# A change to a kernel

A Trainium2 kernel in raw Bass. Each change is traced through the code before it is run; then its result is given, and at the end why.

## The inputs

From the reference program:

~~~python
D_MODEL = 1024
BATCH = 1
SEQ = 256
DEPTH = 2
NORM_EPS = 1e-6
ROPE_THETA = 500000.0
A_HEADS = 4
A_HEAD_DIM = 64
A_WIDTH = A_HEADS * A_HEAD_DIM
A_DECAY_LORA = 64
A_ICLR_LORA = 64
A_GATE_LORA = 160
A_GN_EPS = 64e-5
A_SIZES = (A_WIDTH, A_WIDTH, A_WIDTH, A_DECAY_LORA, A_ICLR_LORA, A_GATE_LORA)
A_PROJ = sum(A_SIZES)
B_HEADS = 4
B_HEAD_DIM = 64
B_WIDTH = B_HEADS * B_HEAD_DIM
B_ROT_DIM = B_HEAD_DIM // 4
B_PATTERNS = ((128, 1), (512, 4), (2048, 16))
B_BLOCK = 128
B_PROJ = 3 * B_WIDTH
C_HEADS = 4
C_NOPE_DIM = 128
C_ROPE_DIM = 64
C_V_DIM = 128
C_Q_LORA = 256
C_KV_LORA = 128
C_WIDTH = C_HEADS * C_V_DIM
C_Q_BLOCK = 128
C_PROJ = C_Q_LORA + C_KV_LORA + C_ROPE_DIM
MIX_WIDTH = A_WIDTH + B_WIDTH + C_WIDTH
P_TOTAL = A_PROJ + B_PROJ + C_PROJ
D_FF = ((8 * D_MODEL + 767) // 768) * 256
HEAD_DIM = 64
MEM_HEADS = 4
MEM_WIDTH = MEM_HEADS * HEAD_DIM
SB_HEADS = (D_MODEL - MEM_WIDTH) // (2 * HEAD_DIM)
MOBA_HEADS = SB_HEADS
SB_WIDTH = SB_HEADS * HEAD_DIM
def setup_inputs(seed=0):
    out = dict(first_inputs(seed))
    for name, value in second_inputs(seed + 1).items():
        if name != "x":
            out[name + "_2"] = value
    return out
def setup_inputs(seed=0):
    import zlib
    import numpy as np
    out = dict(_drawn_inputs(seed))
    spreads = {}
    factors = {'attn_norm_g': 2.669,
     'a_decay_up': 5.286,
     'a_k_k': 7.391,
     'a_k_a': 5.259,
     'a_ln_w': 6.452,
     'a_ln_b': 5.55,
     'c_q_norm_g': 8.0,
     'c_kv_norm_g': 8.0,
     'final_norm_g': 2.668,
     'norm_g_2': 5.115,
     'mem_norm_g_2': 8.0,
     'final_norm_g_2': 2.797}
    for name, (base, spread) in spreads.items():
        noise = np.random.default_rng([zlib.crc32(name.encode()), seed]).standard_normal(out[name].shape)
        drawn = base * np.exp(spread * noise) if base else spread * noise
        out[name] = __import__('jax').numpy.asarray(drawn.astype(out[name].dtype))
    for name, factor in factors.items():
        out[name] = (out[name] * factor).astype(out[name].dtype)
    return out
~~~

## The kernel

This version passes the check below. Parts that the changes do not touch are left out, as marked.

~~~python
import math
from contextlib import ExitStack
import numpy as np
import concourse.bass as bass
from concourse import mybir
fp32 = mybir.dt.float32
f32r = mybir.dt.float32r
i32 = mybir.dt.int32
ALU = mybir.AluOpType
ACT = mybir.ActivationFunctionType
AX = mybir.AxisListType
T, D, DEPTH, P = 256, 1024, 2, 128
NT = T // P
# ... lines 14 to 16 left out
CHUNK = 2048
# ... lines 18 to 26 left out
T_WA, T_XG, T_MISC, T_CKV, T_K, T_R, T_V, T_CQ, T_BQ, T_BK = 0, 1, 2, 3, 4, 6, 8, 10, 12, 14
MIXED = [T_WA, T_XG, T_MISC] + list(range(T_K, T_V + 2))
# ... lines 29 to 31 left out
S_SBQ, S_SBK, S_MBQ, S_MBK, S_MEQ, S_GATE = 0, 3, 6, 9, 12, 14
# ... lines 33 to 44 left out
    at = 0
# ... lines 46 to 57 left out
        array, at, w = CONSTS[name]
# ... lines 59 to 101 left out
    ch = p % HD
# ... lines 103 to 110 left out
class Chain:
    def __init__(self, K, eng, own):
        self.K, self.eng, self.own = K, eng, own
    def post(self, ins, name=None):
        ins.then_inc(*self.K.up(name or self.own))
    def sync(self, name=None):
        name = name or self.own
        self.eng.wait_ge(self.K.sem(name), self.K.total[name])
    def __call__(self, ins, name=None):
# ... lines 120 to 126 stand in the diff
        hi, lo = K.sb("w_hi", [P, 2, CHUNK], f32r), K.sb("w_lo", [P, 2, CHUNK], f32r)
        self.raw = [raw[:, i, :] for i in range(2)]
        self.split = [(hi[:, i, :], lo[:, i, :]) for i in range(2)]
        self.RAW, self.SPL, self.width = 2, 2, CHUNK // self.PIECES
        self.chunk_in = [K.sem(f"chunk_in{i}") for i in range(self.RAW)]
        self.hi_ready, self.lo_ready, self.chunk_used = K.sem("hi_ready"), K.sem("lo_ready"), K.sem("chunk_used")
        io = K.io
        self.src = ([("w_mix1", 0, i) for i in range(N_MIX1)] + [("w_ffn", 0, i) for i in range(N_FFN)]
# ... lines 135 to 175 stand in the diff
        return self.split[(self.first + i) % self.SPL]
def two(ap):
    return ap.rearrange("p (j t) -> p j t", j=2)
class Kernel:
    def __init__(self, nc, ctx, io):
        self.nc, self.ctx, self.io = nc, ctx, io
# ... lines 182 to 186 left out
        self.st = Stream(self)
        self.SQ = self.sb("squares", [P, 3, 512])
        self.RSALL = self.sb("norm_rs", [P, T + NT])
        self.RSB, self.RS = self.RSALL[:, 0:T], self.RSALL[:, T:T + NT]
        self.cst_sb = {"both": self.sb("consts_both", [P, WIDTH["both"]]), "prm": self.PRMS}
        self.banks = [ctx.enter_context(nc.psum_tensor(f"bank{i}", [P, 512], fp32)) for i in range(8)]
# ... lines 193 to 196 left out
    def sem(self, name):
        if name not in self.sems:
            self.sems[name] = self.ctx.enter_context(self.nc.semaphore(name))
        return self.sems[name]
# ... lines 201 to 203 left out
    def up(self, name, n=1):
        self.total[name] = self.total.get(name, 0) + n
        return self.sem(name), n
    def at(self, name, n):
        return self.sem(name), self.base.get(name, 0) + n
    def cst(self, name):
        array, at, w = CONSTS[name]
        return self.cst_sb[array][:, at:at + w]
    def prm(self, at, n=1):
# ... lines 213 to 215 left out
        self.K, self.nc, self.n, self.chunk, self.gain = K, K.nc, n, chunk, gain
# ... lines 217 to 232 left out
    def hi(self, act, p):
        self.wait_x(act, p)
        for k in (2 * p, 2 * p + 1):
            self.nc.scalar.activation(self.K.HI[:, k, :], self.K.X[:, k, :], ACT.Identity, bias=self.K.cst("zero"),
                                      scale=self.gain[:, k:k + 1]).then_inc(self.K.sem("h_hi"), 1)
    def lo(self, dve, p):
        for k in (2 * p, 2 * p + 1):
            dve.wait_ge(self.K.sem("h_hi"), KT * self.n + k + 1)
            self.nc.vector.scalar_tensor_tensor(self.K.LO[:, k, :], self.K.X[:, k, :], self.gain[:, k:k + 1],
                                                self.K.HI[:, k, :].bitcast(fp32), ALU.mult,
                                                ALU.subtract).then_inc(self.K.sem("h_lo"), 1)
    def squares(self, act, p):
        self.wait_x(act, p)
        if p == 3:
            act.wait_ge(self.K.sem("square_sum"), 4 * self.n + 1)
        self.nc.scalar.activation(two(self.K.SQ[:, (0, 1, 2, 1)[p], :]), self.K.X[:, 2 * p:2 * p + 2, :], ACT.Square,
                                  bias=self.K.cst("zero")).then_inc(self.K.sem("squares"), 1)
    def square_sum(self, dve, p):
        SQ, sem = self.K.SQ, self.K.sem
        dve.wait_ge(sem("squares"), 4 * self.n + p + 1)
        if p > 1:
            dve.wait_ge(sem("square_sum"), 4 * self.n + p - 1)
        self.nc.vector.tensor_tensor(SQ[:, 0, :], SQ[:, 0, :], SQ[:, (0, 1, 2, 1)[p], :],
                                     ALU.add).then_inc(sem("square_sum"), 1)
        if p == 3:
            dve.wait_ge(sem("square_sum"), 4 * self.n + 3)
            self.nc.vector.tensor_tensor(SQ[:, 2, 0:T], SQ[:, 0, 0:T], SQ[:, 0, T:2 * T],
                                         ALU.add).then_inc(sem("square_sum"), 1)
    def spread(self, pe, bank):
        pe.wait_ge(self.K.sem("square_sum"), 4 * self.n + 4)
        total, ones = self.K.SQ[:, 2, 0:T], self.K.cst("ones")
        for t in range(NT):
            self.nc.tensor.matmul(bank[:, T + t:T + t + 1], total[:, t * P:(t + 1) * P], ones[:, 0:1], start=True, stop=True)
        self.nc.tensor.matmul(bank[:, 0:T], ones, total, start=True, stop=True).then_inc(self.K.sem("rms_sum"), 1)
    def root(self, act, bank):
        act.wait_ge(self.K.sem("rms_sum"), self.n + 1)
        self.nc.scalar.activation(self.K.RSALL[:, :], bank[:, 0:T + NT], ACT.Sqrt, scale=1.0 / D,
                                  bias=self.K.cst("eps")).then_inc(self.K.sem("rms"), 1)
# ... lines 271 to 280 left out
    def hi(self, act, p):
        act.wait_ge(self.K.sem("gains"), 1)
        super().hi(act, p)
# ... lines 284 to 292 left out
        SQ2, sem = self.SQ2, self.K.sem
# ... lines 294 to 321 left out
                                  bias=self.K.cst("eps")).then_inc(self.K.sem("second_rms"), 1)
# ... lines 323 to 333 left out
class Attention:
    def __init__(self, K, c, tag, groups, bank):
        self.K, self.groups = K, groups
        self.banks = K.banks[bank:bank + 4]
        self.PR = K.sb("probs_" + tag, [P, NT, 4, T], c=c)
        self.PRS = [self.PR] * len(groups)
        self.PRT = K.sb("probsT_" + tag, [P, 4, 2 * T], c=c)
# ... lines 341 to 351 left out
    def softmax_max(self, dve, ch, g, kt, scale, bias, ts=range(NT)):
        V, nh = self.K.nc.vector, self.groups[g]
# ... lines 354 to 368 left out
    def softmax_exp(self, act, g, kt, ts=range(NT)):
        for t in ts:
            act.wait_ge(*self.K.at("maxes", NT * g + t + 1))
            for x in range(self.groups[g]):
                pr = self.PRS[g][:, t, x, 0:kt[t]]
                last = self.K.nc.scalar.activation(pr, pr, ACT.Exp, bias=self.NM[:, t, x:x + 1],
                                                   accum_out=self.SU[:, t, x:x + 1])
            last.then_inc(*self.K.up("exps"))
    def softmax_div(self, dve, ch, g, kt, ts=range(NT)):
        V, nh = self.K.nc.vector, self.groups[g]
# ... lines 379 to 398 left out
    def copy_T(self, act, g, kt):
        w = kt[0] + kt[1]
        for x in range(self.groups[g]):
            act.wait_ge(*self.K.at("probs_T", self.before(g) + x + 1))
            self.K.nc.scalar.activation(self.PRT[:, x, 0:w], self.banks[x][:, 0:w],
                                        ACT.Copy).then_inc(*self.K.up("probs_T_sb"))
    def values(self, pe, g, kt, value, out):
        pe.wait_ge(*self.K.at("probs_T_sb", self.before(g + 1)))
        q1 = 0 if kt[0] == T else P
        for x in range(self.groups[g]):
            o = out(x)
            self.K.nc.tensor.matmul(o[:, 0:T], value(x, 0), self.PRT[:, x, 0:T], start=True, stop=False)
            last = self.K.nc.tensor.matmul(o[:, q1:T], value(x, 1), self.PRT[:, x, T:2 * T - q1],
                                           start=False, stop=True)
# ... lines 413 to 457 stand in the diff
    V, S, TE, G = nc.vector, nc.scalar, nc.tensor, nc.gpsimd
    HI, LO, RT = K.HI, K.LO, first["rope_tables"]
    N = N_MIX1
    SML = first["small_w"]
# ... lines 462 to 465 left out
    MHI, MLO = first["mixed_hi"], first["mixed_lo"]
# ... lines 467 to 472 stand in the diff
    KA2 = K.sb("half_ka", [P, 2, 2], c=c)
# ... lines 474 to 477 left out
    CUM, TZ, TA, GG = flat(0), flat(2), two(flat(3)), two(flat(4))
# ... lines 479 to 483 left out
    KD, BD, BON = two(flat(11)), two(flat(12)), two(flat(3))
# ... lines 485 to 491 left out
    att.PRS[1] = RW[:, 5:9, :].rearrange("p t (x n) -> p t x n", x=2).rearrange("p (t y) x n -> p t (y x) n", t=NT)
# ... lines 493 to 505 left out
    CV = K.sb("lat_v", [P, NT, 512], c=c)
    SQ = CV[:, :, :].rearrange("p t c -> p (t c)")[:, 0:768].rearrange("p (j t) -> p j t", j=3)
# ... lines 508 to 522 left out
        dve.wait_ge(sem("pos_in"), 16)
# ... lines 524 to 527 left out
    def rope_angles(dve, ch):
        for part in (c1, c2, c3):
            ch(V.scalar_tensor_tensor(ang[:, :], turns[:, :], -part, ang[:, :], ALU.mult, ALU.add))
        ch.post(V.tensor_scalar(SINS[:, 1, :], ang[:, :], pi, -pi, ALU.min, ALU.max), "angles")
        ch(V.tensor_scalar(turns[:, :], ang[:, :], math.pi / 2, -2 * math.pi, ALU.is_gt, ALU.mult))
        ch(V.scalar_tensor_tensor(r[:, :], ang[:, :], math.pi / 2, turns[:, :], ALU.add, ALU.add))
        ch.post(V.tensor_scalar(SINS[:, 0, :], r[:, :], pi, -pi, ALU.min, ALU.max), "angles")
# ... lines 535 to 589 left out
        pe.wait_ge(sem("consts_in"), 16)
# ... lines 591 to 597 left out
        pe.wait_ge(sem("consts_in"), 16)
# ... lines 599 to 605 left out
    def tokens_pe(pe, n):
# ... lines 607 to 612 left out
        src, bank = ((KD, 7), (BD, 5))[n]
# ... lines 614 to 618 left out
    def grams_pe(pe, t):
        if t == 0:
            pe.wait_ge(*at("a_ready", 2))
# ... lines 622 to 628 stand in the diff
                for hb in range(2):
# ... lines 630 to 752 left out
    rows = lambda x: slice(64 * (x % 2), 64 * (x % 2) + 64)
# ... lines 754 to 760 stand in the diff
        pe.wait_ge(*at("roped", 2))
        if t == 1:
            pe.wait_ge(*at("v_projected", NT))
        att.scores(0, DIL_KT, lambda o, x, t, n: TE.matmul(
            o, QK[rows(x), x // 2, t * P:(t + 1) * P], QK[rows(x), 2 + x // 2, 0:n], start=True, stop=True), (t,))
    def dil_turn_pe(pe):
        pe.wait_ge(*at("lat_sb", 8))
        pe.wait_ge(*at("lat_roped", 2))
        att.transpose(pe, 0, DIL_KT)
    def dil_values_pe(pe):
# ... lines 771 to 784 stand in the diff
        pe.wait_ge(*at("maxes", 1 if n < 2 else 2))
# ... lines 786 to 791 left out
    def lat_dup_pe(pe):
# ... lines 793 to 799 stand in the diff
                             CN[:, 0, :], start=True, stop=True)
# ... lines 801 to 825 left out
    def proj_part(pe, q, p):
        hi, lo = st.slot(q)
# ... lines 828 to 830 left out
        if p == 0 and q == 7:
# ... lines 832 to 838 stand in the diff
                o, w = bank[:, x * T:(x + 1) * T], slice(k * T + x * P, k * T + (x + 1) * P)
# ... lines 840 to 852 left out
    def proj(pe, q, parts=range(4)):
        for p in parts:
            proj_part(pe, q, p)
    def out_part(pe, q, p):
        hi, lo = st.slot(C_IN1 + q)
# ... lines 858 to 872 left out
    def shift(act, q):
# ... lines 874 to 878 left out
        for x, t in enumerate(mixed_tiles(q)):
            S.activation(SHF[:, x, 1:T + 1], PJ[:, t, :], ACT.Identity, bias=cst("zero"),
                         scale=prm(Q_MU, MIXED.index(t))).then_inc(*up("shifted"))
# ... lines 882 to 896 left out
    def kk_squares(act):
        act.wait_ge(*at("mixed", 5))
        for i in range(2):
            S.activation(KKS[:, i, :], PJ[:, T_K + i, :], ACT.Square, scale=prm(Q_KK, i),
                         bias=cst("zero")).then_inc(*up("kk_sq"))
    def kk_raw(act):
        act.wait_ge(*at("tanhs", 4))
        for i in range(2):
            S.activation(T1[:, i, :], TA[:, i, :], ACT.Identity, scale=KA2[:, 0, i:i + 1],
                         bias=KA2[:, 1, i:i + 1]).then_inc(*up("k_factor"))
        for i in range(2):
            S.activation(KK[:, i, :], PJ[:, T_K + i, :], ACT.Identity, scale=prm(Q_KK, i),
# ... lines 909 to 915 stand in the diff
    def decay_queries(act):
        act.wait_ge(*at("decays", 1))
        act.wait_ge(*at("decay_sum", 2))
        S.activation(ER, ER, ACT.Exp, scale=HALF_DECAY, bias=cst("zero")).then_inc(*up("decays"))
        S.activation(EA, EA, ACT.Exp, scale=HALF_DECAY, bias=cst("zero")).then_inc(*up("decays"))
    def decay_between(act):
        act.wait_ge(*at("fx_sum", 1))
        S.activation(FX[:, :, :], FX[:, :, :], ACT.Exp, scale=HALF_DECAY, bias=cst("zero")).then_inc(*up("fx"))
    def kk_root(act):
        act.wait_ge(*at("kk_ss", 1))
        act.wait_ge(*at("decay_sum", 2))
        S.activation(T2[:, :, :], two(banks[3][:, :]), ACT.Sqrt, bias=cst("zero")).then_inc(*up("kk_norm"))
    def gate_scale(act):
        act.wait_ge(*at("gated_bonus", 2))
        for i in range(2):
            S.activation(GG[:, i, :], GG[:, i, :], ACT.Identity, bias=cst("zero"),
                         scale=prm(Q_LW, i)).then_inc(*up("gate_scaled"))
    def tokens_sb(act, n):
        dst, bank = ((VT, 4), (KTT, 7), (BTT, 5), (RHS[:, :, 0, :], 4), (RHS[:, :, 1, :], 5))[n]
        act.wait_ge(*at("tokens_T", n + 1))
# ... lines 936 to 954 stand in the diff
                        each(cst("lev")[:, lv * CL:(lv + 1) * CL], 4), ALU.mult).then_inc(*up("inv_t"))
    def dil_values_sb(act):
        st.used(act, C_IN1)
        for t in range(NT):
            S.activation(DV[:, t, :], banks[4][:, t * T:(t + 1) * T], ACT.Copy,
                         scale=K.RS[:, t:t + 1]).then_inc(*up("v_projected"))
    def solved(act, t):
        act.wait_ge(*at("solve", t + 1))
        S.activation(WU[:, 4 * t:4 * t + 4, :, :], banks[t][:, :].rearrange("p (u e c) -> p u e c", u=4, e=2),
                     ACT.Copy, scale=-1.0).then_inc(*up("solved"))
# ... lines 965 to 992 left out
    def evacuate(dve, q):
        st.used(dve, q + 1)
        V.tensor_tensor(PJ[:, 2 * q:2 * q + 2, :], two(banks[4 + q % 4][:, :]), RSB2,
                        ALU.mult).then_inc(*up("projected"))
# ... lines 997 to 1040 left out
    def bonus(dve, ch):
        dve.wait_ge(*at("rk_sum", 1))
# ... lines 1043 to 1049 stand in the diff
    def grams_mask(dve, t):
# ... lines 1051 to 1071 left out
    def inv_step(dve, lv, t):
        first = 0 if lv < 4 else 1
        xy = XY[:, t, first:2, :, :].rearrange("p e u c -> p (e u) c")
        dve.wait_ge(*at("inv_prod", 2 * lv + t + 1))
        dve.wait_ge(*at("inv_xy", 2 * lv + t + 1))
# ... lines 1077 to 1087 stand in the diff
        dve.wait_ge(sem("rope_in"), 32)
        dve.wait_ge(*at("turned", n + 1))
        rope(PJ[:, a:a + 2, :], banks[5 + n][:, :], 0, QK[:, 2 * n:2 * n + 2, :], ch, "roped")
# ... lines 1091 to 1135 left out
    def ya_lo(dve):
        dve.wait_ge(*at("ya_hi", 1))
        V.tensor_tensor(MLO[:, 0:2, :], YC[:, :, :], MHI[:, 0:2, :].bitcast(fp32), ALU.subtract).then_inc(*up("ya_lo"))
    def yb_lo(dve):
        dve.wait_ge(*at("yb_hi", 1))
        V.tensor_tensor(MLO[:, 2:4, :], two(banks[4][:, :]), MHI[:, 2:4, :].bitcast(fp32),
                        ALU.subtract).then_inc(*up("yb_lo"))
    def yc_lo(dve):
        for i in range(2):
            dve.wait_ge(*at("yc_hi", i + 1))
            V.tensor_tensor(MLO[:, 4 + 2 * i:6 + 2 * i, :], two(banks[4 + i][:, :]),
# ... lines 1147 to 1163 stand in the diff
        if layer == 0:
            rope_copies(sp)
        for i in range(9, N + 2):
# ... lines 1167 to 1177 stand in the diff
        proj(pe, 4)
# ... lines 1179 to 1260 left out
        for q in (2, 3):
            for p in range(4):
# ... lines 1263 to 1272 stand in the diff
        lora_tanh(act)
# ... lines 1274 to 1346 left out
        after.squares(act, 3)
# ... lines 1348 to 1356 stand in the diff
        ch.post(V.tensor_scalar(KA2[:, 1, :], prm(Q_KA, 0, 2), -0.5, 1.0, ALU.mult, ALU.add), "params")
# ... lines 1358 to 1376 stand in the diff
        st.split_lo(dve, 4, 0)
# ... lines 1378 to 1473 left out
    def _(pool):
        pool.wait_ge(*at("xg_tanh", 2))
        G.tensor_scalar(SX[:, :, :], SX[:, :, :], 0.5, 0.5, ALU.mult, ALU.add).then_inc(*up("xg_sig"))
        pool.wait_ge(*at("k2", 1))
        pool.wait_ge(*at("decays", 3))
        G.tensor_tensor(KD[:, :, :], K2[:, :, :], EN[:, :, :], ALU.mult).then_inc(*up("kr_ready"))
        pool.wait_ge(*at("mixed", 7))
        for i in range(2):
            G.tensor_tensor(RD[:, i, :], PJ[:, T_R + i, :], ER[:, i * T:(i + 1) * T],
                            ALU.mult).then_inc(*up("kr_ready"))
def stage_ffn(K, block, c, layer, norm, after, later):
    nc, io, sem, cst, banks, st, up, at = K.nc, K.io, K.sem, K.cst, K.banks, K.st, K.up, K.at
    V, S, TE = nc.vector, nc.scalar, nc.tensor
# ... lines 1487 to 1490 left out
    UPS = K.sb("up", [P, 2, T], c=c)
# ... lines 1492 to 1495 left out
    def proj_part(pe, i, p):
        hi, lo = st.slot(i)
        bank = banks[4 + i % 4]
        if p == 0 and i >= 4:
            pe.wait_ge(*at("up_used" if i % 2 else "gate_used", (i - 4) // 2 + 1))
        if p % 2 == 0:
            st.arrived(pe, i, p // 2)
        for k in (2 * p, 2 * p + 1):
            for x in range(2):
                o, w = bank[:, x * T:(x + 1) * T], slice(k * T + x * P, k * T + (x + 1) * P)
                if i == 0 and x == 0:
                    norm.wait_h(pe, k)
                TE.matmul(o, hi[:, w], HI[:, k, :], start=(k == 0 and x == 0), stop=False)
                TE.matmul(o, hi[:, w], LO[:, k, :], start=False, stop=False)
                last = TE.matmul(o, lo[:, w], HI[:, k, :], start=False, stop=(k == KT - 1 and x == 1))
        if p == 3:
            last.then_inc(st.chunk_used, 1)
    def down_part(pe, i, p):
        hi, lo = st.slot(i)
# ... lines 1515 to 1555 left out
    def _(sp):
        for i in range(2, N + 2):
            st.load(sp, i)
            if i == 5:
                st.used(sp, 1)
                norm.wait_h(sp, KT - 1)
            if layer == 0 and i == 5:
                sp.dma_start(later["small_w"][:, 0:768], io["small"][1][:, 0:768]).then_inc(sem("small_in"), 16)
            if layer == 0 and i == 9:
                sp.dma_start(later["small_w"][:, 768:], io["small"][1][:, 768:]).then_inc(sem("latent_w_in"), 16)
            if layer == 1 and i == 5:
                sp.dma_start(K.cst_sb["second"][:, :], io["consts_second"]).then_inc(sem("second_in"), 16)
            if layer == 1 and i == 8:
                sp.dma_start(later["mem"], io["mem_channels"]).then_inc(sem("mem_in"), 16)
            if layer == 1 and i == 12:
                sp.dma_start(later["mem_tokens"], io["mem"]).then_inc(sem("mem_tokens_in"), 16)
    @block.tensor
    def _(pe):
        for p in range(4):
            proj_part(pe, 0, p)
        for i in range(1, DOWN):
            for p in range(4):
                proj_part(pe, i, p)
            if i == 2:
                norm.spread(pe, banks[0])
        norm.wait_rs(pe)
        for i in range(DOWN, N):
            for p in range(4):
                down_part(pe, i, p)
# ... lines 1585 to 1616 left out
        ch = Chain(K, dve, "dve_step")
# ... lines 1618 to 1652 left out
def stage_mix2(K, block, c, layer, norm, after, second, out):
    nc, io, sem, cst, banks, st, up, at = K.nc, K.io, K.sem, K.cst, K.banks, K.st, K.up, K.at
    V, S, TE = nc.vector, nc.scalar, nc.tensor
    HI, LO, N = K.HI, K.LO, N_MIX2
    Q_MB, Q_V, Q_MEQ, Q_MK, Q_MV, Q_GATE, OUT0 = 3, 6, 9, 10, 11, 12, 16
    MEM, MRS, MSS, MRC, GT = (second[x] for x in ("mem", "mem_rs_row", "mem_ss", "mem_rs", "gates"))
    MEMT = second["mem_tokens"]
    spread = lambda row: row.rearrange("p (j t) -> p j t", j=1).to_broadcast([P, 2, T])
# ... lines 1661 to 1664 left out
    PJ = K.sb("proj2", [P, N_PT2, T], c=c)
    PV = K.sb("proj2_v", [P, 3, NT, 256], c=c)
    att = Attention(K, c, "2", [4, 2, 4], 0)
# ... lines 1668 to 1672 left out
    ZS = K.sb("sb_z", [P, 6, 384], c=c)
    LL = K.sb("sb_l", [P, 6, 384], c=c)
# ... lines 1675 to 1690 left out
        hi, lo = st.slot(q)
# ... lines 1692 to 1715 left out
    def proj(pe, q, parts=range(4)):
        for p in parts:
            proj_part(pe, q, p)
    def out_part(pe, q, p):
        hi, lo = st.slot(OUT0 + q)
# ... lines 1721 to 1739 left out
        elif q >= 2 and p == 1:
            last.then_inc(sem("out_done"), 1)
    def mem_spread(pe):
# ... lines 1743 to 1749 stand in the diff
        if h >= 2:
# ... lines 1751 to 1786 left out
    def stick_exp(act, x):
        act.wait_ge(*at("sb_abs", 3 * x + 3))
        w = slice(3 * x, 3 * x + 3)
        S.activation(LL[:, w, :], LL[:, w, :], ACT.Exp, scale=-1.0, bias=cst("zero")).then_inc(*up("sb_exp"))
    def stick_log(act, x):
        act.wait_ge(*at("sb_exp", x + 1))
        w = slice(3 * x, 3 * x + 3)
        S.activation(LL[:, w, :], LL[:, w, :], ACT.Ln, bias=cst("one")).then_inc(*up("sb_l"))
    def stick_weights(act, h):
        act.wait_ge(*at("sb_arg", h + 1))
        S.activation(LL[:, h, :], LL[:, h, :], ACT.Exp, bias=cst("zero")).then_inc(*up("sb_w"))
    def stick_softplus(dve, ch, x):
# ... lines 1799 to 1805 stand in the diff
        ch.post(V.tensor_tensor(LL[:, h, :], banks[4 + h % 2][:, 0:384], ZS[:, h, :], ALU.add), "sb_arg")
    CAUSAL, FULL = [P, T], [T, T]
    MASK = [cst("causal")[:, P:T], cst("causal")]
    GROUPS = ((0, CAUSAL, MASK), (4, CAUSAL, MASK), (0, FULL, None))
    OUT_BANK = (0, 4, 0)
    def soft_scores(pe, g, t):
        base, kt, _ = GROUPS[g]
# ... lines 1813 to 1819 stand in the diff
# ... lines 1820 to 1836 left out
    def soft_values(pe, g):
        base, kt, _ = GROUPS[g]
# ... lines 1839 to 1865 left out
    def rope(dve, ch, i):
        tab = lambda n: cst(n).rearrange("p (j t) -> p j t", j=1).to_broadcast([P, 2, T])
        dve.wait_ge(*at("turned", i + 1))
        src = PJ[:, S_MBQ + 2 * i:S_MBQ + 2 * i + 2, :]
        ch.post(V.tensor_tensor(R1[:, :, :], src, tab("cos2"), ALU.mult))
        ch(V.tensor_tensor(R2[:, :, :], two(banks[i][:, :]), tab("sin2"), ALU.mult))
        ch(V.tensor_tensor(src, R1[:, :, :], R2[:, :, :], ALU.add), "roped")
# ... lines 1873 to 1879 stand in the diff
        w = slice(2 * p, 2 * p + 2)
        dve.wait_ge(*at("gates", p + 1))
        dve.wait_ge(*at("out_sb", (2, 3, 4, 5)[p]))
        ch(V.tensor_tensor(OUT[:, w, :], OUT[:, w, :], GT[:, w, :], ALU.mult), "gated")
    def gated_hi(act, p):
        act.wait_ge(*at("gated", p + 1))
        S.activation(MHI[:, 2 * p:2 * p + 2, :], OUT[:, 2 * p:2 * p + 2, :], ACT.Copy).then_inc(*up("gated_hi"))
    def gated_lo(dve, p):
        w = slice(2 * p, 2 * p + 2)
        dve.wait_ge(*at("gated_hi", p + 1))
        V.tensor_tensor(MLO[:, w, :], OUT[:, w, :], MHI[:, w, :].bitcast(fp32),
                        ALU.subtract).then_inc(*up("gated_lo"))
    def out_copy(act, bank, tile, n):
        src = bank[:, 0:n * T].rearrange("p (j t) -> p j t", j=n)
# ... lines 1894 to 1901 left out
    def values_sb(act, q):
        st.used(act, q + 1)
        for t in range(NT):
            rs = K.RS if q < Q_MV else MRC
            dst = PV[:, q - Q_V, t, :] if q < Q_MV else MV[:, t, :]
            S.activation(dst, proj_bank(q)[:, t * T:(t + 1) * T], ACT.Copy,
                         scale=rs[:, t:t + 1]).then_inc(*up("v_projected"))
# ... lines 1909 to 1920 stand in the diff
            S.activation(MHI[:, k, :], MEM[:, k, :], ACT.Identity, bias=cst("zero"),
                         scale=g_mem(k)).then_inc(*up("mem_h_hi"))
    def mem_lo(dve, ks):
        for k in ks:
            dve.wait_ge(*at("mem_h_hi", k + 1))
# ... lines 1926 to 1939 stand in the diff
            dst, row = MK[:, :, :], MRS[:, :]
        else:
            tile = 2 * q if q < Q_V else S_MEQ if q == Q_MEQ else S_GATE + 2 * (q - Q_GATE)
            dst, row = PJ[:, tile:tile + 2, :], K.RSB
        V.tensor_tensor(dst, two(proj_bank(q)[:, :]), spread(row), ALU.mult).then_inc(*up("projected"))
    @block.sync
    def _(sp):
        for i in range(2, N + 2):
            st.load(sp, i)
        if layer == 1:
            after.store(sp, out)
    @block.tensor
    def _(pe):
# ... lines 1953 to 2137 left out
        ch = Chain(K, dve, "dve_step")
# ... lines 2139 to 2271 left out
    def hi(self, act, p):
        self.wait_x(act, p)
        for k in (2 * p, 2 * p + 1):
            last = self.nc.scalar.activation(self.scaled[:, k * T:(k + 1) * T], self.K.X[:, k, :], ACT.Identity,
                                             bias=self.K.cst("zero"), scale=self.gain[:, k:k + 1])
        last.then_inc(self.K.sem("scaled"), 1)
# ... lines 2278 to 2285 left out
        pe.wait_ge(self.K.sem("square_sum"), 4 * self.n + 4)
# ... lines 2287 to 2290 left out
    def root(self, act, bank):
        act.wait_ge(self.K.sem("rms_sum"), self.n + 1)
        self.nc.scalar.activation(self.K.RS, bank[:, 0:NT], ACT.Sqrt, scale=1.0 / D,
                                  bias=self.K.cst("eps")).then_inc(self.K.sem("rms"), 1)
# ... lines 2295 to 2320 left out
        K = Kernel(nc, ctx, io)
        GAINS = K.sb("gains", [P, KT])
        block = ctx.enter_context(nc.Block())
        first, second = {}, {}
# ... lines 2325 to 2327 left out
            first["positions"] = K.sb("positions", [P, T], i32, c)[:, :]
# ... lines 2329 to 2332 left out
            K.cst_sb["first"] = K.sb("consts_first", [P, WIDTH["first"]], c=c)
# ... lines 2334 to 2349 left out
            second["gates"] = K.sb("gates", [P, 8, T], c=c)
            second["mem_tokens"] = second["gates"].rearrange("p (t x) c -> p t (x c)", t=NT)
            second["mem_rs_row"] = K.sb("mem_rs_row", [P, T], c=c)
            second["mem_ss"] = K.sb("mem_ss", [P, NT], c=c)
            second["mem_rs"] = K.sb("mem_rs", [P, NT], c=c)
# ... lines 2355 to 2371 left out
    layers, k, _ = w.shape
# ... lines 2373 to 2398 left out
    io = {"w_mix1": flat_chunks(parts)}
    gate, up = (tiles_k(a[n], r(FF)) for n in ("ffn_w_gate", "ffn_w_up"))
# ... lines 2401 to 2411 left out
    first = np.concatenate([columns(p) for p in prm], 2)
# ... lines 2413 to 2449 left out
    io = {n: nc.dram_tensor(f"in_{n}", a.shape, mybir.dt.from_np(a.dtype), kind="ExternalInput").ap()
          for n, a in arrays.items()}
# ... lines 2452 to 2455 left out
~~~

## The check

Each version is built for the chip and then run in the instruction-level simulator with its race detector on. The run must end, and the outputs must be finite and agree with the reference within bounds. A version can fail by a data race, a semaphore race, a deadlock, NaN or inf, wrong values, a read of memory that it has not written, or a refusal by the build. The simulator fills memory that was never written with NaN and refuses most reads of bytes that still belong to an earlier tile.

## Change 1, to the kernel above

~~~diff
--- before.py
+++ after.py
@@ -120,7 +120,7 @@
         self.post(ins, name)
         self.sync(name)
 class Stream:
-    PIECES = 2
+    PIECES, FIRST = 2, 2
     def __init__(self, K):
         self.K, self.nc = K, K.nc
         raw = K.sb("w_raw", [P, 2, CHUNK])
@@ -135,41 +135,67 @@
                     + [("w_mix1", 1, i) for i in range(N_MIX1)] + [("w_ffn", 1, i) for i in range(N_FFN)]
                     + [("w_mix2", n, i) for n in range(DEPTH) for i in range(N_MIX2)])
         self.src = [io[n][layer, i] for n, layer, i in self.src]
-        self.first = 0
+        self.first, self.extra = 0, None
+    def raw_slot(self, g):
+        return self.extra[g - 2] if g in (2, 3) else self.raw[g % self.RAW]
+    def ready(self, g, p):
+        return self.PIECES * (g - self.FIRST) + p + 1
+    def quarter(self, ap, q):
+        return ap[:, q * CHUNK // 4:(q + 1) * CHUNK // 4]
+    def load_quarter(self, sp, g, q):
+        sp.dma_start(self.quarter(self.raw[g], q), self.quarter(self.src[g], q)).then_inc(
+            self.K.sem("quarter_in" if g == q == 0 else f"quarters_in{q}"), 16)
+    def split_quarter_hi(self, act, g, q):
+        if q == 0:
+            act.wait_ge(self.K.sem("quarters_in0" if g else "quarter_in"), 16)
+        else:
+            act.wait_ge(self.K.sem(f"quarters_in{q}"), 32)
+        self.nc.scalar.activation(self.quarter(self.split[g][0], q), self.quarter(self.raw[g], q),
+                                  ACT.Copy).then_inc(self.K.sem("quarter_hi"), 1)
+    def split_quarter_lo(self, dve, g, q):
+        dve.wait_ge(self.K.sem("quarter_hi"), 2 * q + g + 1)
+        hi, lo = (self.quarter(x, q) for x in self.split[g])
+        self.nc.vector.tensor_tensor(lo, self.quarter(self.raw[g], q), hi.bitcast(fp32),
+                                     ALU.subtract).then_inc(self.K.sem("quarter_lo"), 1)
+    def quarter_arrived(self, pe, g, q):
+        pe.wait_ge(self.K.sem("quarter_lo"), 2 * q + g + 1)
     def piece(self, ap, p):
         return ap[:, p * self.width:(p + 1) * self.width]
     def has(self, i):
         return self.first + i < len(self.src)
-    def load_piece(self, sp, i, p):
-        g = self.first + i
-        sp.dma_start(self.piece(self.raw[g % self.RAW], p), self.piece(self.src[g], p)).then_inc(
-            self.K.sem(f"first_piece{p}"), 16)
+    def load_halves(self, sp):
+        for p in range(self.PIECES):
+            sp.dma_start(self.piece(self.raw_slot(2), p), self.piece(self.src[2], p)).then_inc(
+                self.K.sem(f"half_in{p}"), 16)
     def load(self, sp, i):
         g = self.first + i
         if g >= len(self.src):
             return
-        if g >= self.RAW:
-            sp.wait_ge(self.hi_ready, self.PIECES * (g - self.RAW + 1))
-            sp.wait_ge(self.lo_ready, self.PIECES * (g - self.RAW + 1))
-        sp.dma_start(self.raw[g % self.RAW], self.src[g]).then_inc(self.chunk_in[g % self.RAW], 16)
+        if g in (4, 5):
+            sp.wait_ge(self.K.sem("quarter_hi"), g + 3)
+            sp.wait_ge(self.K.sem("quarter_lo"), g + 3)
+        elif g > 5:
+            sp.wait_ge(self.hi_ready, self.ready(g - self.RAW, 1))
+            sp.wait_ge(self.lo_ready, self.ready(g - self.RAW, 1))
+        sp.dma_start(self.raw_slot(g), self.src[g]).then_inc(self.chunk_in[g % self.RAW], 16)
     def split_hi(self, act, i, p):
         g = self.first + i
-        if g == 0:
-            act.wait_ge(self.K.sem(f"first_piece{p}"), 16)
+        if g == 2:
+            act.wait_ge(self.K.sem(f"half_in{p}"), 16)
         elif p == 0:
-            act.wait_ge(self.chunk_in[g % self.RAW], 16 * (g // self.RAW + (1 if g % self.RAW else 0)))
-        if p == 0 and g >= self.SPL:
+            act.wait_ge(self.chunk_in[g % self.RAW], 16 * ((g - 1) // self.RAW))
+        if p == 0:
             act.wait_ge(self.chunk_used, g - self.SPL + 1)
         hi = self.piece(self.split[g % self.SPL][0], p)
-        self.nc.scalar.activation(hi, self.piece(self.raw[g % self.RAW], p), ACT.Copy).then_inc(self.hi_ready, 1)
+        self.nc.scalar.activation(hi, self.piece(self.raw_slot(g), p), ACT.Copy).then_inc(self.hi_ready, 1)
     def split_lo(self, dve, i, p):
         g = self.first + i
-        dve.wait_ge(self.hi_ready, self.PIECES * g + p + 1)
+        dve.wait_ge(self.hi_ready, self.ready(g, p))
         hi, lo = (self.piece(x, p) for x in self.split[g % self.SPL])
-        self.nc.vector.tensor_tensor(lo, self.piece(self.raw[g % self.RAW], p), hi.bitcast(fp32),
+        self.nc.vector.tensor_tensor(lo, self.piece(self.raw_slot(g), p), hi.bitcast(fp32),
                                      ALU.subtract).then_inc(self.lo_ready, 1)
     def arrived(self, pe, i, p):
-        pe.wait_ge(self.lo_ready, self.PIECES * (self.first + i) + p + 1)
+        pe.wait_ge(self.lo_ready, self.ready(self.first + i, p))
     def used(self, eng, i):
         eng.wait_ge(self.chunk_used, self.first + i)
     def slot(self, i):
@@ -413,45 +439,42 @@
         last.then_inc(*self.K.up("values"))
 def stage_start(K, block, norm, gains, first):
     nc, io, sem, st, up, at = K.nc, K.io, K.sem, K.st, K.up, K.at
-    V, S = nc.vector, nc.scalar
+    V, S, TE = nc.vector, nc.scalar, nc.tensor
+    WARM = 7
     @block.sync
     def _(sp):
         sp.dma_start(K.PRMS[:, :], io["prm"]).then_inc(sem("prm_in"), 16)
         x_pair = lambda p: (K.X[:, 2 * p:2 * p + 2, :], io["x_channels"][:, 2 * p:2 * p + 2, :])
-        sp.dma_start(*x_pair(0)).then_inc(sem("x_in0"), 16)
-        st.load_piece(sp, 0, 0)
-        sp.dma_start(*x_pair(1)).then_inc(sem("x_in1"), 16)
-        sp.dma_start(*x_pair(2)).then_inc(sem("x_in2"), 16)
-        st.load_piece(sp, 0, 1)
-        sp.dma_start(*x_pair(3)).then_inc(sem("x_in3"), 16)
-        st.load(sp, 1)
-        sp.dma_start(first["positions"], io["positions"]).then_inc(sem("pos_in"), 16)
+        for q in range(4):
+            sp.dma_start(*x_pair(q)).then_inc(sem(f"x_in{q}"), 16)
+            st.load_quarter(sp, 0, q)
+            st.load_quarter(sp, 1, q)
+    @block.tensor
+    def _(pe):
+        pe.wait_ge(sem("zeros"), 1)
+        for _ in range(WARM):
+            TE.matmul(K.banks[0][:, 0:T], K.RSALL[:, 0:P], K.RSALL[:, 0:T], start=True, stop=True)
     @block.scalar
     def _(act):
+        act.wait_ge(sem("zeros"), 1)
+        S.activation(K.RSALL[:, T:T + 1], K.RSALL[:, 0:1], ACT.Sqrt, bias=K.RSALL[:, 1:2])
         act.wait_ge(sem("prm_in"), 16)
-        norm.hi(act, 0)
-        st.split_hi(act, 0, 0)
-        norm.hi(act, 1)
-        norm.hi(act, 2)
-        st.split_hi(act, 0, 1)
-        norm.squares(act, 0)
-        norm.hi(act, 3)
-        norm.squares(act, 1)
-        norm.squares(act, 2)
-        norm.squares(act, 3)
-        st.split_hi(act, 1, 0)
+        for q in range(4):
+            norm.hi(act, q)
+            st.split_quarter_hi(act, 0, q)
+            st.split_quarter_hi(act, 1, q)
+            if q < 3:
+                norm.squares(act, q)
     @block.vector
     def _(dve):
-        ch = Chain(K, dve, "dve_step")
+        V.memset(K.RSALL[:, :], 0.0).then_inc(sem("zeros"), 1)
         dve.wait_ge(sem("prm_in"), 16)
-        norm.lo(dve, 0)
-        st.split_lo(dve, 0, 0)
-        norm.lo(dve, 1)
-        norm.lo(dve, 2)
-        st.split_lo(dve, 0, 1)
-        norm.lo(dve, 3)
-        norm.square_sum(dve, 1)
-        st.split_lo(dve, 1, 0)
+        for q in range(4):
+            norm.lo(dve, q)
+            st.split_quarter_lo(dve, 0, q)
+            st.split_quarter_lo(dve, 1, q)
+            if q in (1, 2):
+                norm.square_sum(dve, q)
         V.tensor_tensor(gains, K.prm(Q_G1, KT), K.prm(Q2_G, KT), ALU.mult).then_inc(sem("gains"), 1)
 def stage_mix1(K, block, c, layer, norm, after, first):
     nc, io, sem, cst, banks, st, up, at = K.nc, K.io, K.sem, K.cst, K.banks, K.st, K.up, K.at
@@ -467,6 +490,8 @@
     PJ = K.sb("proj", [P, N_PT, T], c=c)
     DV = K.sb("dil_v", [P, NT, 256], c=c)
     att = Attention(K, c, "1", [4, 4], 4)
+    if layer == 0:
+        st.extra = [att.PR.rearrange("p t x n -> p (t x n)"), att.PRT.rearrange("p x n -> p (x n)")]
     SHF = K.sb("shift_part", [P, 2, T + 1], c=c)
     MU1 = K.sb("one_minus_mu", [P, 9], c=c)
     HALF = K.sb("half_prm", [P, 4], c=c)
@@ -622,7 +647,7 @@
             pe.wait_ge(*at("b_ready", 1))
             pe.wait_ge(*at("kr_ready", 3))
         else:
-            pe.wait_ge(*at("gate_out", 1))
+            pe.wait_ge(*at("gates", 1))
             pe.wait_ge(*at("bonus", 1))
         for i in range(2):
             for kb, src in enumerate((KD, BD)):
@@ -754,7 +779,7 @@
     def turn_pe(pe, n):
         pe.wait_ge(*at("projected", 7 + n))
         if n == 0:
-            pe.wait_ge(*at("lat_rms", 2))
+            pe.wait_ge(*at("inner_rms", 2))
         a = (T_BQ, T_BK)[n]
         TE.matmul(banks[5 + n][:, :], cst("rotb"), PJ[:, a:a + 2, :], start=True, stop=True).then_inc(*up("turned"))
     def dil_scores_pe(pe, t):
@@ -771,14 +796,14 @@
         att.values(pe, 0, DIL_KT, lambda x, k: DV[:, k, x * HD:(x + 1) * HD],
                   lambda x: banks[4][rows(x), (x // 2) * T:(x // 2 + 1) * T])
     def lat_squares_pe(pe):
-        pe.wait_ge(*at("lat_sq", 2))
+        pe.wait_ge(*at("inner_squares", 2))
         pe.wait_ge(*at("tokens", 5))
         TE.matmul(banks[5][:, 0:T], cst("ones"), SQ[:, 0, :], start=True, stop=True)
         for t in range(NT):
             for k in range(2):
                 last = TE.matmul(banks[5][:, T + t:T + t + 1], SQ[:, 1 + k, t * P:(t + 1) * P],
                                  cst("ones")[:, 0:1], start=(k == 0), stop=(k == 1))
-        last.then_inc(*up("lat_ss"))
+        last.then_inc(*up("inner_sums"))
     def lat_query_pe(pe, n):
         pe.wait_ge(sem("latent_w_in"), 16 * (layer + 1))
         pe.wait_ge(*at("cq_scaled", 2))
@@ -793,7 +818,7 @@
         pe.wait_ge(*at("maxes", 2))
         TE.matmul(banks[5][:, 0:T], cst("dup"), PJ[:, T_MISC, :], start=True, stop=True).then_inc(*up("lat_out"))
     def lat_key_pe(pe, n):
-        pe.wait_ge(*at("lat_norm", 1))
+        pe.wait_ge(*at("inner_norm", 1))
         pe.wait_ge(*at("lat_sb", n + 1))
         for j in range(2):
             last = TE.matmul(banks[6 + n][:, j * T:(j + 1) * T], WUKV[:, (2 * n + j) * P:(2 * n + j + 1) * P],
@@ -832,7 +857,9 @@
             pe.wait_ge(*at("tokens", 2))
         if p == 0 and q == 8:
             pe.wait_ge(*at("tokens", 4))
-        if p % 2 == 0:
+        if layer == 0 and q < 2:
+            st.quarter_arrived(pe, q, p)
+        elif p % 2 == 0:
             st.arrived(pe, q, p // 2)
         for k in (2 * p, 2 * p + 1):
             for x in range(2):
@@ -909,7 +936,7 @@
                          bias=cst("zero")).then_inc(*up("kk_raw"))
     def gate_out(act):
         act.wait_ge(*at("gate_sum", 1))
-        S.activation(GG[:, :, :], two(banks[2][:, :]), ACT.Copy).then_inc(*up("gate_out"))
+        S.activation(GG[:, :, :], two(banks[2][:, :]), ACT.Copy).then_inc(*up("gates"))
     def decay_keys(act):
         act.wait_ge(*at("decay_sum", 1))
         S.activation(EN[:, :, :], two(ER), ACT.Exp, scale=-HALF_DECAY, bias=cst("zero")).then_inc(*up("decays"))
@@ -936,19 +963,19 @@
         S.activation(dst, chunks(banks[bank][:, :]), ACT.Copy).then_inc(*up("tokens"))
     def lat_squares_key(act):
         act.wait_ge(*at("projected", 2))
-        S.activation(SQ[:, 0, :], PJ[:, T_CKV, :], ACT.Square, bias=cst("zero")).then_inc(*up("lat_sq"))
+        S.activation(SQ[:, 0, :], PJ[:, T_CKV, :], ACT.Square, bias=cst("zero")).then_inc(*up("inner_squares"))
     def lat_squares_query(act):
         act.wait_ge(*at("projected", 6))
-        S.activation(SQ[:, 1:3, :], PJ[:, T_CQ:T_CQ + 2, :], ACT.Square, bias=cst("zero")).then_inc(*up("lat_sq"))
+        S.activation(SQ[:, 1:3, :], PJ[:, T_CQ:T_CQ + 2, :], ACT.Square, bias=cst("zero")).then_inc(*up("inner_squares"))
         for k in range(2):
             S.activation(CN[:, 1 + k, :], PJ[:, T_CQ + k, :], ACT.Identity, bias=cst("zero"),
                          scale=prm(Q_CQ, k)).then_inc(*up("cq_scaled"))
     def lat_root(act):
-        act.wait_ge(*at("lat_ss", 1))
+        act.wait_ge(*at("inner_sums", 1))
         S.activation(R1[:, 0, :], banks[5][:, 0:T], ACT.Sqrt, scale=1.0 / 128,
-                     bias=cst("eps")).then_inc(*up("lat_rms"))
+                     bias=cst("eps")).then_inc(*up("inner_rms"))
         S.activation(RSQ[:, :], banks[5][:, T:T + NT], ACT.Sqrt, scale=1.0 / 256,
-                     bias=cst("eps")).then_inc(*up("lat_rms"))
+                     bias=cst("eps")).then_inc(*up("inner_rms"))
     def inv_t_sb(dve, lv, t):
         dve.wait_ge(*at("t_prod", 2 * lv + t + 1))
         V.tensor_tensor(TI[:, 4 * t:4 * t + 4, :], chunks(banks[t][:, 0:T]),
@@ -1043,7 +1070,7 @@
         dve.wait_ge(*at("mixed", 9))
         ch(V.tensor_tensor(BON[:, :, :], two(banks[3][:, :]), PJ[:, T_V:T_V + 2, :], ALU.mult), "bonus")
     def bonus_gate(dve):
-        dve.wait_ge(*at("gate_out", 1))
+        dve.wait_ge(*at("gates", 1))
         for i in range(2):
             V.scalar_tensor_tensor(BON[:, i, :], BON[:, i, :], prm(Q_LB, i), GG[:, i, :], ALU.add,
                                    ALU.mult).then_inc(*up("gated_bonus"))
@@ -1077,11 +1104,11 @@
         V.tensor_tensor(xy, xy, chunks(banks[2 + t][:, first * T:2 * T]),
                         ALU.subtract).then_inc(*up("inv_xy"))
     def lat_norm(dve, ch):
-        dve.wait_ge(*at("lat_rms", 2))
+        dve.wait_ge(*at("inner_rms", 2))
         ch.post(V.reciprocal(RSQ[:, :], RSQ[:, :]))
         ch(V.reciprocal(R1[:, 0, :], R1[:, 0, :]))
         ch(V.scalar_tensor_tensor(CN[:, 0, :], PJ[:, T_CKV, :], prm(Q_CKV), R1[:, 0, :],
-                                  ALU.mult, ALU.mult), "lat_norm")
+                                  ALU.mult, ALU.mult), "inner_norm")
         ch.post(V.tensor_scalar(RSQ[:, :], RSQ[:, :], LAT_SCALE, None, ALU.mult))
     def dil_rope(dve, ch, n):
         a = (T_BQ, T_BK)[n]
@@ -1147,17 +1174,22 @@
                             MHI[:, 4 + 2 * i:6 + 2 * i, :].bitcast(fp32), ALU.subtract).then_inc(*up("yc_lo"))
     @block.sync
     def _(sp):
-        st.load(sp, 2)
         if layer == 0:
+            st.load_halves(sp)
             sp.dma_start(SML[:, 0:768], io["small"][0][:, 0:768]).then_inc(sem("small_in"), 16)
-            sp.dma_start(K.cst_sb["first"][:, 0:512], io["consts_first"][:, 0:512]).then_inc(sem("within_in"), 16)
+        else:
+            st.load(sp, 2)
         st.load(sp, 3)
         if layer == 0:
-            sp.dma_start(K.cst_sb["both"][:, :], io["consts_both"]).then_inc(sem("consts_in"), 16)
+            sp.dma_start(K.cst_sb["first"][:, 0:512], io["consts_first"][:, 0:512]).then_inc(sem("within_in"), 16)
+            sp.dma_start(first["positions"], io["positions"]).then_inc(sem("pos_in"), 16)
         st.load(sp, 4)
         if layer == 0:
+            sp.dma_start(K.cst_sb["both"][:, :], io["consts_both"]).then_inc(sem("consts_in"), 16)
+        st.load(sp, 5)
+        if layer == 0:
             sp.dma_start(K.cst_sb["first"][:, 512:], io["consts_first"][:, 512:]).then_inc(sem("first_in"), 16)
-        for i in range(5, 9):
+        for i in range(6, 9):
             st.load(sp, i)
             if layer == 0 and i == 6:
                 sp.dma_start(SML[:, 768:N_SMALL], io["small"][0][:, 768:]).then_inc(sem("latent_w_in"), 16)
@@ -1167,11 +1199,18 @@
             st.load(sp, i)
     @block.tensor
     def _(pe):
-        proj(pe, 0)
-        proj(pe, 1, (0, 1))
-        norm.spread(pe, banks[0])
-        proj(pe, 1, (2, 3))
-        proj(pe, 2)
+        if layer == 0:
+            for p in range(4):
+                proj_part(pe, 0, p)
+                proj_part(pe, 1, p)
+            norm.spread(pe, banks[0])
+            proj(pe, 2)
+        else:
+            proj(pe, 0)
+            proj(pe, 1, (0, 1))
+            norm.spread(pe, banks[0])
+            proj(pe, 1, (2, 3))
+            proj(pe, 2)
         lora_pe(pe)
         gate_pe(pe)
         proj(pe, 3)
@@ -1263,10 +1302,16 @@
                 out_part(pe, q, p)
     @block.scalar
     def _(act):
-        st.split_hi(act, 1, 1)
-        norm.root(act, banks[0])
-        st.split_hi(act, 2, 0)
-        st.split_hi(act, 2, 1)
+        if layer == 0:
+            norm.squares(act, 3)
+            st.split_hi(act, 2, 0)
+            norm.root(act, banks[0])
+            st.split_hi(act, 2, 1)
+        else:
+            st.split_hi(act, 1, 1)
+            norm.root(act, banks[0])
+            st.split_hi(act, 2, 0)
+            st.split_hi(act, 2, 1)
         shift(act, 0)
         lat_squares_key(act)
         shift(act, 1)
@@ -1348,9 +1393,12 @@
     @block.vector
     def _(dve):
         ch = Chain(K, dve, "dve_step")
-        st.split_lo(dve, 1, 1)
-        norm.square_sum(dve, 2)
+        if layer:
+            st.split_lo(dve, 1, 1)
+            norm.square_sum(dve, 2)
         norm.square_sum(dve, 3)
+        if layer == 0:
+            st.split_lo(dve, 2, 0)
         ch.post(V.tensor_scalar(MU1[:, :], prm(Q_MU, 0, 9), -1.0, 1.0, ALU.mult, ALU.add), "params")
         ch.post(V.tensor_scalar(HALF[:, :], prm(Q_W0, 0, 4), 0.5, None, ALU.mult), "params")
         ch.post(V.tensor_scalar(KA2[:, 0, :], prm(Q_KA, 0, 2), 0.5, None, ALU.mult), "params")
@@ -1358,19 +1406,22 @@
         ch.post(V.memset(SHF[:, :, 0:1], 0.0), "params")
         ch.sync("params")
         norm.inverse(dve)
-        st.split_lo(dve, 2, 0)
-        evacuate(dve, 0)
-        st.split_lo(dve, 2, 1)
+        if layer:
+            st.split_lo(dve, 2, 0)
+            evacuate(dve, 0)
+            st.split_lo(dve, 2, 1)
+        else:
+            st.split_lo(dve, 2, 1)
+            evacuate(dve, 0)
         evacuate(dve, 1)
         mix(dve, 0)
         mix(dve, 1)
         if layer == 0:
             rope_turns(dve, ch)
+            rope_angles(dve, ch)
         st.split_lo(dve, 3, 0)
         evacuate(dve, 2)
         st.split_lo(dve, 3, 1)
-        if layer == 0:
-            rope_angles(dve, ch)
         mix(dve, 2)
         dve.wait_ge(sem("within_in"), 16)
         decay_scan(dve, ch)
@@ -1743,7 +1794,7 @@
         pe.wait_ge(*at("roped", 1))
         pe.wait_ge(*at("mem_rs_diag", NT))
         TE.matmul(banks[0][:, 0:T], cst("ones"), DG, start=True,
-                  stop=True).then_inc(*up("mem_rs_spread"))
+                  stop=True).then_inc(*up("inner_sums"))
     def stick_scores(pe, h):
         if h == 0:
             projected(pe, 2)
@@ -1799,7 +1850,7 @@
         dve.wait_ge(*at("sb_l", x + 1))
         dve.wait_ge(*at("sb_zm", 3 * x + 3))
         w = slice(3 * x, 3 * x + 3)
-        ch(V.scalar_tensor_tensor(LL[:, w, :], ZS[:, w, :], 0.0, LL[:, w, :], ALU.max, ALU.add), "sb_sp")
+        ch(V.scalar_tensor_tensor(LL[:, w, :], ZS[:, w, :], 0.0, LL[:, w, :], ALU.max, ALU.add))
         ch(V.tensor_tensor(LM[:, w, :], LL[:, w, :], BC("sbneg", 3), ALU.mult), "sb_lom")
     def stick_args(dve, ch, h):
         dve.wait_ge(*at("sb_sum", h + 1))
@@ -1813,7 +1864,7 @@
         if g == 0 and t == 0:
             pe.wait_ge(*at("roped", 3))
         if g == 0 and t == 1 and layer == 0:
-            pe.wait_ge(*at("mem_rs_row", 1))
+            pe.wait_ge(*at("inner_norm", 1))
         if g == 1 and t == 0:
             pe.wait_ge(*at("probs_T_sb", 4))
         if g == 1 and t == 1:
@@ -1873,7 +1924,7 @@
     def gate(act, p):
         projected(act, Q_GATE + p)
         if p == 0 and layer == 0:
-            act.wait_ge(*at("mem_rms", 1))
+            act.wait_ge(*at("inner_rms", 1))
         S.activation(GT[:, 2 * p:2 * p + 2, :], PJ[:, S_GATE + 2 * p:S_GATE + 2 * p + 2, :], ACT.Silu,
                      bias=cst("zero")).then_inc(*up("gates"))
     def gated(dve, ch, p):
@@ -1909,12 +1960,12 @@
     def mem_squares(act, t):
         act.wait_ge(sem("mem_tokens_in"), 16)
         if t:
-            act.wait_ge(*at("mem_squares", t))
+            act.wait_ge(*at("inner_squares", t))
         S.activation(SQUARES, MEMT[:, t, :], ACT.Square, bias=cst("zero"),
-                     accum_out=MSS[:, t:t + 1]).then_inc(*up("mem_squares"))
+                     accum_out=MSS[:, t:t + 1]).then_inc(*up("inner_squares"))
     def mem_root(act):
-        act.wait_ge(*at("mem_squares", NT))
-        S.activation(MRC[:, :], MSS[:, :], ACT.Sqrt, scale=1.0 / D, bias=cst("eps")).then_inc(*up("mem_rms"))
+        act.wait_ge(*at("inner_squares", NT))
+        S.activation(MRC[:, :], MSS[:, :], ACT.Sqrt, scale=1.0 / D, bias=cst("eps")).then_inc(*up("inner_rms"))
     def mem_hi(act, ks):
         act.wait_ge(sem("mem_in"), 16)
         for k in ks:
@@ -1926,14 +1977,14 @@
             V.scalar_tensor_tensor(MLO[:, k, :], MEM[:, k, :], g_mem(k), MHI[:, k, :].bitcast(fp32),
                                    ALU.mult, ALU.subtract).then_inc(*up("mem_h_lo"))
     def mem_diagonal(dve, ch):
-        dve.wait_ge(*at("mem_rms", 1))
-        ch(V.reciprocal(MRC[:, :], MRC[:, :]), "mem_rs")
+        dve.wait_ge(*at("inner_rms", 1))
+        ch(V.reciprocal(MRC[:, :], MRC[:, :]))
         for t in range(NT):
             V.tensor_scalar(DG[:, t * P:(t + 1) * P], cst("ident"), MRC[:, t:t + 1], None,
                             ALU.mult).then_inc(*up("mem_rs_diag"))
     def mem_row(dve, ch):
-        dve.wait_ge(*at("mem_rs_spread", 1))
-        ch(V.tensor_copy(MRS[:, :], banks[0][:, 0:T]), "mem_rs_row")
+        dve.wait_ge(*at("inner_sums", 1))
+        ch(V.tensor_copy(MRS[:, :], banks[0][:, 0:T]), "inner_norm")
     def evacuate(dve, q):
         st.used(dve, q + 1)
         if q == Q_MK:
~~~

### Trace

1. The hunks, in order.
- Stream gains `FIRST`, `extra`, `raw_slot`, `ready` and the quarter methods (`quarter_in`, `quarters_in0..3`, `quarter_hi`, `quarter_lo`). `load_piece` becomes `load_halves` (`half_in0/1`). The counts in `load`, `split_hi`, `split_lo` and `arrived` change.
- stage_start: x pairs and quarters interleaved; a PE warm-up on bank 0; `zeros`; a Sqrt into `RSALL[:, T:T+1]`.
- stage_mix1: `st.extra` over `att.PR` and `att.PRT`.
- `gate_out` becomes `gates`; the lat and mem names become `inner_squares/sums/rms/norm`; `sb_sp` and `mem_rs` fall back to `dve_step`.
- `proj_part`: quarter waits for layer 0, q<2.
- SP, PE, ACT and DVE programs of mix1 reordered for layer 0.

2. Do the quarter counts agree? ACT emits per q: g=0, then g=1, each adding 1 to `quarter_hi`, so (q,g) makes 2q+g+1. First: 1, 2; q=2: 5, 6; last: 7, 8. DVE waits for the same value and emits `quarter_lo` in the same order. PE waits `quarter_lo` 2p+q+1 in `proj_part(q,p)`. Part p reads columns 2p·256 to (2p+2)·256, 512 wide; `quarter` is 2048/4=512. They match.

3. Can a quarter DMA's wait be met by another DMA? (0,0) owns `quarter_in`, (1,0) owns `quarters_in0`, both awaited at 16. For q=1..3 two DMAs share `quarters_in{q}`, and both splits wait for 32, the full sum. The Trainium skill's DMA page warns that partial counts prove nothing when two DMAs in flight share a semaphore; the full sum leaves no partial case.

4. Chunks from 2 on. `ready(g,p)`=2(g-2)+p+1: chunk 2 gives 1, 2; chunk 3 gives 3, 4. No full-chunk split happens before chunk 2 in layer 0: stage_start uses quarters only and mix1 begins with `split_hi(act, 2, 0)`. `chunk_in`: g=3 puts 16 on [1], waits 16·(2//2)=16; g=4 puts 16 on [0], waits 16; g=5 waits 32; g=6 waits 32. Chunk 2 uses `half_in`. All agree.

5. Raw slot reuse. g=4 overwrites raw[0] after `quarter_hi` and `quarter_lo` reach 7, which is (q=3,g=0). g=5 waits for 8, (3,1). g=6 waits `ready(4,1)`=6, the last half of chunk 4. For layer 1, g lies far above 5 and takes the last branch. No early overwrite.

6. Split slots. `split_hi(2,0)` waits `chunk_used` ≥ 1. PE runs (0,0),(1,0),…,(0,3),(1,3), so the first increment is chunk 0's and the second chunk 1's; the deciding increment in mix1's `proj_part` is in left-out lines, but the ffn twin increments at p==3. Chunk 0's PE reads followed `quarter_lo` 7, so DVE's reads of the same hi slot are past too.

7. Do PR and PRT hold anything else while chunks 2 and 3 sit there? Sizes: 2·4·256=2048 and 4·512=2048 columns fp32, exactly CHUNK. placeholder `copy_T` writes PRT after `probs_T`, later still. Whether a left-out buffer (`ang`, `r`, `SINS`) aliases PR cannot be seen. `second["gates"].rearrange` shows that `K.sb` results take `rearrange`.

8. The warm-up. DVE memsets all 258 columns, posts `zeros`; PE and ACT wait. PE reads columns 0:256, ACT reads 0 and 1 and writes 256: disjoint. `bias` is a zeroed column, so Sqrt(0)=0, and no constant is read before `prm_in`. Does `root` overwrite RSALL under a running warm matmul? `root` waits `rms_sum`, raised by a later matmul; the Trainium skill's TensorE page says matmuls complete in program order. The ACT write of column 256 precedes `squares` on ACT, whose count leads through `square_sum` and `rms_sum` to `root`. Bank 0 before `spread` has PE writes only. The matmul is fp32 SBUF into PSUM, 256 columns: legal.

9. Square sums. `squares(0..2)` in stage_start, `squares(3)` first in mix1's ACT, writing SQ 1 after `square_sum` ≥ 1. DVE emits `square_sum(1)` at q=1 (waits squares 2), (2) at q=2 (waits 3, and sum 1), (3) in mix1 (waits 4, 2, then 3). `spread` waits 4. Order is kept, and (2) is dropped from mix1 for layer 0 only.

10. Could the new order hang? PE needs `quarter_lo` 8, all from stage_start, where ACT waits on no DVE work beyond `zeros`. Then PE `spread` needs `square_sum` 4; ACT `squares(3)` precedes `split_hi(2,0)`, so DVE `square_sum(3)` is free. DVE `split_lo(2,0)` needs ACT's half 1, which needs `chunk_used` 1: PE reaches that before `spread`. ACT `root` follows, then DVE inverse, `split_lo(2,1)`, `evacuate`. No cycle. SP: `load(4)` and `load(5)` wait only on quarters; `pos_in` is issued before them, so `rope_turns` can go on. `consts_both` and `consts_first[512:]` move behind waits that stage_start alone satisfies.

11. Is `ones` or `zero` needed before `consts_in`? `spread` carries no wait on `consts_in`; where `ones` lives is in left-out lines, apart from `cst_sb` having a "prm" array. PE's `square_sum` follows `prm_in`, which would cover it there. `consts_both` goes later, while readers such as those at lines 590 and 598 wait `consts_in`.

12. Shared names. `gates`: ACT in both stages. `inner_squares`, `inner_rms`: ACT. `inner_sums`: PE. `inner_norm`: DVE. Each is incremented by compute instructions of one engine, so increments stay ordered. Counts: mix1 posts 2, 2, 1, 1; waits are 2, 2, 1, 1. Mix2 posts `inner_squares` NT and waits t, then NT. `at` adds `base`, and names such as `projected`, `turned` and `roped` already span stages in this way. All printed waits on the old names are changed. A waiter on `mem_rs` or `sb_sp` in left-out lines cannot be seen.

13. Semaphore supply. Names gone: `first_piece0/1`, `gate_out`, four `lat_`, `sb_sp`, five `mem_`, 13 in all. Names new: five quarter-in, `quarter_hi`, `quarter_lo`, two `half_in`, `zeros`, four `inner_`, 14. Net growth is one; the total cannot be formed.

14. `rope_angles` moves ahead of `split_lo(3,0)`. It stays behind `rope_turns` and keeps its `ch` syncs, and its `angles` posts merely come sooner. SINS and `r` are written earlier than before; their storage is left out, and nothing printed conflicts.

15. No fault was found. The riskiest new access is the staging of chunks 2 and 3 in `att.PR` and `att.PRT`; `dve.wait_ge(self.hi_ready, self.ready(g, p))`, in DVE order before the softmax, closes it for ACT's reads of `att.PR`. What remains is unseen aliasing, an unseen waiter, or the semaphore limit. The forecast is a pass.

Verdict before the run: it passes the check (chance of passing: 83 in 100).

### Result

The version failed with a semaphore race.

~~~text
SemaphoreRace: Activation (I-1523) waits for semaphore $101 chunk_in1 >= 16, which can be met by SP (I-161) (incremented it to 16) and also by SP (I-170) (incremented it to 32): on hardware the wait may pass after either.
~~~

## Trying a fix

The message concerns Activation's wait for `chunk_in1` >= 16, which belongs to `split_hi` of chunk 3. SP's load of chunk 3 raises it to 16 and SP's load of chunk 5 to 32. The change sets this off in `if g in (4, 5):`, which holds chunk 5 only for `quarter_hi` and `quarter_lo` 8, both reached without chunk 3's wait. Formerly `hi_ready` of chunk 3 ordered the load after it. Two DMAs in flight are unordered, so 16 may come from chunk 5. Chunk 3 can take a semaphore of its own, or a later partner ordered after its wait. Holding load 5 for chunk 3 would undo the extra staging. `mem_tokens_in` serves without a new name: its DMA follows much later loads. Chunks 4 and 6 on `chunk_in0` are safe through `ready(4, 1)`.

~~~diff
--- before.py
+++ after.py
@@ -139,4 +139,6 @@
     def raw_slot(self, g):
         return self.extra[g - 2] if g in (2, 3) else self.raw[g % self.RAW]
+    def arrival(self, g):
+        return self.K.sem("mem_tokens_in") if g == 3 else self.chunk_in[g % self.RAW]
     def ready(self, g, p):
         return self.PIECES * (g - self.FIRST) + p + 1
@@ -178,5 +180,5 @@
             sp.wait_ge(self.hi_ready, self.ready(g - self.RAW, 1))
             sp.wait_ge(self.lo_ready, self.ready(g - self.RAW, 1))
-        sp.dma_start(self.raw_slot(g), self.src[g]).then_inc(self.chunk_in[g % self.RAW], 16)
+        sp.dma_start(self.raw_slot(g), self.src[g]).then_inc(self.arrival(g), 16)
     def split_hi(self, act, i, p):
         g = self.first + i
@@ -184,5 +186,5 @@
             act.wait_ge(self.K.sem(f"half_in{p}"), 16)
         elif p == 0:
-            act.wait_ge(self.chunk_in[g % self.RAW], 16 * ((g - 1) // self.RAW))
+            act.wait_ge(self.arrival(g), 16 * max(1, g // self.RAW - 1))
         if p == 0:
             act.wait_ge(self.chunk_used, g - self.SPL + 1)
@@ -1959,5 +1961,5 @@
                          scale=rs[:, t:t + 1]).then_inc(*up("v_projected"))
     def mem_squares(act, t):
-        act.wait_ge(sem("mem_tokens_in"), 16)
+        act.wait_ge(sem("mem_tokens_in"), 32)
         if t:
             act.wait_ge(*at("inner_squares", t))
~~~

Chunk 3 raises `mem_tokens_in` to 16 alone; the memory tokens raise it to 32 only after SP has waited for later `hi_ready` counts, which follow chunk 3's wait. Chunks 4 and 5 now wait for 16, chunks 6 and 7 for 32, each matching its loads. No semaphore is added. The risks are a left-out wait on `mem_tokens_in` still at 16, and a second race or alias in the staging that this one hid; both look unlikely. Chance of passing: 82 in 100.

The patched version passed the check.

The run bears out the patch, which was not run on a chip; its hunks ran together. It cures the fault: chunk 3 keeps its early load, chunk 5 its quarter gate, and no overlap is given up. "Holding load 5 for chunk 3 would undo the extra staging" is too strong: load 5, and what SP issues behind it, would wait longer, but chunks 2 and 3 would still be staged in `extra` and load 4 would keep its quarter gate. The forecast's left-out waiter on `mem_tokens_in` did not show.

## Why change 1 failed

The rule is in the Trainium skill's DMA page: two in-flight DMAs sharing a semaphore can fill each other's count, and completion is not FIFO per issuing engine. On a chip ACT could split part of chunk 3 from bytes not yet landed, so harm is possible (not run).

Before the change, SP sent chunk 5's load after `hi_ready` reached `self.PIECES * (g - self.RAW + 1)`, so chunk 3's wait was over.

The trace in hindsight. Step 4 went wrong. It wrote "g=3 puts 16 on [1], waits 16·(2//2)=16" and "g=5 waits 32", then "All agree". That checks totals only; it assumed that the first 16 must come from chunk 3. Step 3 had just cited the warning about shared DMA semaphores but applied it only to the quarters.

Step 5 listed chunk 5's gate and asked only whether raw[1] was free. Set beside `raw_slot`, which moves chunk 3 to `extra`, that gate says nothing of chunk 3, so the race was visible before the run.

Step 15 therefore ranked the wrong risk: the buffer's reuse, where the semaphore's reuse had lost its order. Its list of what remains (aliasing, an unseen waiter, the semaphore limit) was incomplete too, since the deciding lines were printed.

To carry over. When a change alters what gates a DMA that shares a completion semaphore with an earlier one, as a new buffer for the earlier chunk can, check that the later DMA's increment is ordered after the earlier wait, or after the increments that this wait counted; matching totals do not show it.
